# A change to a kernel

A Trainium2 kernel in Tile. Each change is traced through the code before it is run; then its result is given, and at the end why.

## The inputs

From the reference program:

~~~python
D_MODEL = 1024
BATCH = 1
SEQ = 1024
DEPTH = 1
DEC_BATCH = 1
DEC_SEQ = 2048
PAST_LEN = 128
N_META = 16
GRID_W = 64
EPS = 1e-6
NEG = -1e30
NA_HEADS = 8
NA_HEAD_DIM = 64
NA_WIDTH = NA_HEADS * NA_HEAD_DIM
NA_WIN_ROWS = 8
NA_WIN_COLS = 16
NA_QBLOCK = 16
NA_KCOLS = 32
ML_HEADS = 4
ML_HEAD_DIM = 128
ML_WIDTH = ML_HEADS * ML_HEAD_DIM
ML_CHUNK = 64
ML_CONV = 3
SPLITS = (NA_WIDTH, NA_WIDTH, NA_WIDTH, NA_WIDTH, 2 * ML_WIDTH, ML_WIDTH, ML_WIDTH, ML_WIDTH, 4 * ML_HEADS, 2 * D_MODEL)
N_IN = sum(SPLITS)
SPLIT_IDX = tuple(int(s) for s in np.cumsum(SPLITS)[:-1])
GATE_OFF = 4 * NA_WIDTH + 5 * ML_WIDTH
kernel_name = 'hybrid_na_mlstm_encoder'
_drawn_inputs = setup_inputs
def setup_inputs(seed: int = 0) -> dict:
    key = jax.random.key(seed)
    ks = jax.random.split(key, 16)
    f32 = jnp.float32
    nrm = jax.random.normal
    x_prompt = nrm(ks[0], (BATCH, SEQ, D_MODEL), f32)
    x_sample = nrm(ks[1], (DEC_BATCH, DEC_SEQ, D_MODEL), f32)
    meta_tokens = nrm(ks[2], (N_META, D_MODEL), f32)
    g_pre = 1.0 + 0.02 * nrm(ks[3], (DEPTH, D_MODEL), f32)
    w_in = nrm(ks[4], (DEPTH, D_MODEL, N_IN), f32) * (D_MODEL ** -0.5)
    b_in = 0.02 * nrm(ks[5], (DEPTH, N_IN), f32)
    fb = jnp.linspace(3.0, 6.0, ML_HEADS, dtype=f32)
    b_in = b_in.at[:, GATE_OFF + ML_HEADS:GATE_OFF + 2 * ML_HEADS].add(fb)
    b_in = b_in.at[:, GATE_OFF + 3 * ML_HEADS:GATE_OFF + 4 * ML_HEADS].add(fb)
    na_rpb = 0.1 * nrm(ks[6], (DEPTH, NA_HEADS, 2 * NA_WIN_ROWS - 1, 2 * NA_WIN_COLS - 1), f32)
    ml_conv_w = nrm(ks[7], (DEPTH, ML_CONV, 2 * ML_WIDTH), f32) * (ML_CONV ** -0.5)
    ml_head_g = 1.0 + 0.02 * nrm(ks[8], (DEPTH, ML_WIDTH), f32)
    w_a = nrm(ks[9], (DEPTH, NA_WIDTH, D_MODEL), f32) * (NA_WIDTH ** -0.5)
    w_b = nrm(ks[10], (DEPTH, ML_WIDTH, D_MODEL), f32) * (ML_WIDTH ** -0.5)
    w_out = nrm(ks[11], (DEPTH, D_MODEL, D_MODEL), f32) * (D_MODEL ** -0.5)
    g_post = 1.0 + 0.02 * nrm(ks[12], (DEPTH, D_MODEL), f32)
    return {'x_prompt': x_prompt, 'x_sample': x_sample, 'meta_tokens': meta_tokens, 'g_pre': g_pre,
            'w_in': w_in, 'b_in': b_in, 'na_rpb': na_rpb, 'ml_conv_w': ml_conv_w, 'ml_head_g': ml_head_g,
            'w_a': w_a, 'w_b': w_b, 'w_out': w_out, 'g_post': g_post}
def setup_inputs(seed=0):
    import zlib
    import numpy as np
    out = dict(_drawn_inputs(seed))
    spreads = {}
    factors = {'na_rpb': 17.943, 'ml_head_g': 13.156, 'g_post': 12.096}
    for name, (base, spread) in spreads.items():
        noise = np.random.default_rng([zlib.crc32(name.encode()), seed]).standard_normal(out[name].shape)
        drawn = base * np.exp(spread * noise) if base else spread * noise
        out[name] = __import__('jax').numpy.asarray(drawn.astype(out[name].dtype))
    for name, factor in factors.items():
        out[name] = (out[name] * factor).astype(out[name].dtype)
    return out
~~~

## The kernel

This version passes the check below. Parts that the changes do not touch are left out, as marked.

~~~python
from collections import deque
from contextlib import ExitStack
import numpy as np
import concourse.bass as bass
import concourse.tile as tile
from concourse import mybir
F32 = mybir.dt.float32
F32R = mybir.dt.float32r
I32 = mybir.dt.int32
AF = mybir.ActivationFunctionType
ALU = mybir.AluOpType
PSUM = bass.MemoryType.PSUM
DRAM = bass.MemoryType.DRAM
P = 128
TCARGS = dict(schedule_with_timeline_sim=True)
D = 1024
KT = D // P
NM = 16
NIN = 6672
TP, TS = 1024, 2048
SEQLEN = (TP, TS)
EPS = 1e-6
# ... lines 23 to 25 left out
C_MQ, C_MK, C_MV, C_MZ, C_MO, C_GA, C_GB = 2048, 2560, 3072, 3584, 4096, 4624, 5648
NB_FM = 52
RPB_BASE, RPB_W = 4 * 32 + 16, 15 * 32 + 16
HALF = 528
WU = 264
CB = 2
BL = CB * P
# ... lines 33 to 50 left out
def _consts():
# ... lines 52 to 59 left out
    R = 32
    for typ, tl in ((0, 0), (1, 1), (2, R // 8 - 1)):
        _, lo, n = _row_types(R)[tl]
        slots = list(range(lo, lo + n))
        slots = [None] + slots if typ == 2 else slots + [None]
        for si, row in enumerate(slots):
            for c0 in range(49):
                m = np.full(64, NEG, np.float32)
                if row is None:
# ... lines 69 to 72 left out
            for ir in range(8):
                r0 = min(max(tl * 8 + ir - 4, 0), R - 8)
                if row is not None and not r0 <= row < r0 + 8:
# ... lines 76 to 83 left out
        masks=masks.reshape(3, 64, 1024),
        tri=np.ascontiguousarray(tri.transpose(1, 0, 2)),
        trimask=np.ascontiguousarray(trimask.transpose(1, 0, 2)),
        eye=np.eye(P, dtype=np.float32),
    )
def _bc(ap, off, n, parts=P):
# ... lines 90 to 96 stand in the diff
        self.xs = []
        self.nu = 1
        self.i, self.o = ins, outs
        self.wreq, self.wraw, self.wrdy, self.wout = deque(), deque(), deque(), 0
        self.wseen, self.wkept, self.xkept = set(), {}, {}
        self.side = []
    def rsqrt8(self, pool, v, shape):
        nc = self.nc
        y = pool.tile(shape, F32, name="nwy", bufs=2)
        t = pool.tile(shape, F32, name="nwt", bufs=2)
        nc.vector.tensor_scalar(y.bitcast(I32), v.bitcast(I32), 1, None, op0=ALU.logical_shift_right)
        nc.vector.tensor_scalar(y.bitcast(I32), y.bitcast(I32), -1.0, MAGIC, op0=ALU.mult, op1=ALU.add)
        for n in range(3):
            nc.vector.scalar_tensor_tensor(t, y, 0.25 ** n, y, op0=ALU.mult, op1=ALU.mult)
            nc.vector.tensor_tensor(t, t, v, op=ALU.mult)
            nc.vector.scalar_tensor_tensor(y, t, 3.0, y, op0=ALU.subtract, op1=ALU.mult)
        return y
    def psum(self, tag, shape):
        return self.pp.tile(shape, F32, name=tag, tag=tag, bufs=BANKS[tag])
# ... lines 116 to 120 left out
    def setup(self, ctx):
        tc, nc, i = self.tc, self.nc, self.i
        self.cp = cp = ctx.enter_context(tc.tile_pool(name="cp", bufs=1))
        self.dp = dp = ctx.enter_context(tc.tile_pool(name="dp", bufs=1, space=DRAM))
        self.pp = ctx.enter_context(tc.tile_pool(name="pp", bufs=2, space=PSUM))
        self.ident = cp.tile([P, P], F32, name="ident")
        nc.sync.dma_start(self.ident, i["eye"])
        warm = cp.tile([P, 1], F32, name="warm")
        nc.gpsimd.memset(warm, 0.0)
        nc.scalar.activation(warm, warm, AF.Square)
    def gain(self, name):
        g = self.wp.tile([P, D], F32, name="gain", bufs=1)
        self.nc.sync.dma_start(g, _bc(self.i[name], 0, D))
        self.nc.vector.tensor_scalar(g, g, -0.125, None, op0=ALU.mult)
        return g
    def setup2(self):
        nc, i, cp, dp = self.nc, self.i, self.cp, self.dp
        self.bfm = cp.tile([P, NB_FM], F32, name="bfm")
        nc.sync.dma_start(self.bfm, i["b_fm"])
        self.bfh = cp.tile([P, NB_FM], F32, name="bfh")
        nc.vector.tensor_scalar(self.bfh, self.bfm, 0.5, None, op0=ALU.mult)
        self.bq8 = cp.tile([P, 4], F32, name="bq8")
        nc.vector.tensor_scalar(self.bq8, self.bfm[:, 0:4], 0.125, None, op0=ALU.mult)
        self.cw = cp.tile([P, 24], F32, name="cw")
# ... lines 145 to 150 stand in the diff
        self.NQ = [[t(f"nq{s}{p}", [P, SEQLEN[s]]) for p in range(4)] for s in range(2)]
        self.NK = [[t(f"nk{s}{p}", [P, SEQLEN[s]]) for p in range(4)] for s in range(2)]
        self.NZ = [[t(f"nz{s}{p}", [P, SEQLEN[s]]) for p in range(4)] for s in range(2)]
# ... lines 154 to 160 stand in the diff
        self.NV = [t(f"nv{s}", [8, SEQLEN[s] // 8, 512]) for s in range(2)]
        self.MV = [t(f"mv{s}", [NM + SEQLEN[s], 512]) for s in range(2)]
        self.SZ = [t(f"sz{s}", [SEQLEN[s], 512]) for s in range(2)]
        self.TO = [t(f"to{s}", [SEQLEN[s], 512]) for s in range(2)]
        self.GA = [t(f"gg{s}", [NM + SEQLEN[s], 16]) for s in range(2)]
        self.NKM = [t(f"nkm{p}", [P, 64]) for p in range(4)]
        self.NVM = t("nvm", [64, 512])
        self.UD = [[t(f"ud{s}{d}", [4 * (1 + SEQLEN[s] // P), P]) for d in range(2)] for s in range(2)]
    def wload(self):
        while self.wreq and sum(x[1] is not None for x in self.wraw) < 2:
            key, srcs, nk, w = self.wreq.popleft()
            raw = None
            if key not in self.wseen:
                self.wseen.add(key)
                raw = self.wp.tile([P, 4 * WU], F32, name="wraw", bufs=2)
                v = raw[:, :nk * w].rearrange("p (k c) -> p k c", k=nk)
                k = 0
                for s in srcs:
                    n = s.shape[0] // P
                    self.nc.sync.dma_start(v[:, k:k + n, :], s.rearrange("(k p) c -> p k c", p=P))
                    k += n
            self.wraw.append((key, raw, nk, w))
    def wpump(self):
        nc, wp = self.nc, self.wp
        self.wload()
        while self.wraw and self.wout < NBW:
            key, raw, nk, w = self.wraw.popleft()
            n = nk * w
            hi = wp.tile([P, 4 * WU], F32R, name="whi", bufs=NBW)
            lo = wp.tile([P, 4 * WU], F32R, name="wlo", bufs=NBW)
            if raw is None:
                for x, d in zip((hi, lo), self.wkept[key]):
                    nc.sync.dma_start(x[:, :n].bitcast(F32), d[:, :])
            else:
                nc.scalar.activation(hi[:, :n], raw[:, :n], AF.Copy)
                self.nu += 1
                eng = nc.vector if self.nu > 4 else nc.gpsimd
                eng.tensor_tensor(lo[:, :n], raw[:, :n], hi[:, :n].bitcast(F32), op=ALU.subtract)
                self.wkept[key] = []
                for x, part in ((hi, "h"), (lo, "l")):
                    d = self.dp.tile([P, n], F32, name=f"w{part}{len(self.wkept)}")
                    nc.sync.dma_start(d[:, :], x[:, :n].bitcast(F32))
                    self.wkept[key].append(d)
            self.wrdy.append([x[:, :n].rearrange("p (k c) -> p k c", k=nk) for x in (hi, lo)])
            self.wout += 1
            self.wload()
    def wtake(self, n):
        self.wpump()
        return [self.wrdy.popleft() for _ in range(n)]
    def wdone(self, n=1):
        self.wout -= n
        self.wpump()
    def build_half(self, s, t0, meta, res, tags=("pj",), xp=None, per=4):
        nc, wp = self.nc, self.wp
        if (s, t0) in self.xkept:
            yield
            yield "scaled"
            x = []
            for name, part in zip(("xh", "xl"), self.xkept[s, t0]):
                x.append(wp.tile([P, KT, HALF], F32R, name=name, bufs=2))
                for k in range(0, KT, 4):
                    nc.sync.dma_start(x[-1][:, k:k + 4, :512].bitcast(F32), part[:, k:k + 4, :])
                yield
            res.append(tuple(x))
# ... lines 225 to 234 left out
        for grp in js:
            xs = []
            for ap, n, col in grp:
                xr = (xp or wp).tile([P, D], F32, name="xr", bufs=5 if xp else 4)
                nc.sync.dma_start(xr[:n], ap)
                xs.append((xr, n, col))
# ... lines 241 to 258 left out
            for xr, n, col in xs:
                for e in range(2):
                    pt = self.psum(tags[cnt % len(tags)], [P, 4, P])
# ... lines 262 to 276 left out
    def fm_evac(self, col, s, t0, meta, chunks, ps):
        nc, wp = self.nc, self.wp
        bi = (col // P) if col < 4608 else 36 + (col - 4624) // P
        bias = self.bfm[:, bi:bi + 1]
        st = wp.tile([P, HALF], F32, name="st", bufs=4)
# ... lines 282 to 289 left out
                zb = wp.tile([P, HALF], F32, name="st", bufs=4)
# ... lines 291 to 297 left out
        if C_MQ <= col < C_MV:
            dst = (self.MQ if col < C_MK else self.MK)
            h = (col % 512) // P
            lo = 0 if meta else NM + t0
# ... lines 302 to 310 left out
        if meta and C_NK <= col < C_NV:
            km = wp.tile([P, 64], F32, name="km", bufs=1)
            nc.gpsimd.memset(km, 0.0)
            nc.gpsimd.tensor_copy(km[:, 8:24], st[:, :NM])
            nc.gpsimd.tensor_copy(km[:, 32:48], st[:, :NM])
            nc.sync.dma_start(self.NKM[(col % 512) // P][:, :], km)
    def fm_half(self, col, w, x, s, t0, meta, done=None):
        if not meta:
            chunks = [(0, 512)]
        elif C_MQ <= col < C_MV or C_NK <= col < C_NV:
# ... lines 321 to 324 left out
        for q, (c0, c1) in enumerate(chunks):
            p = self.psum("pj", [P, 512])
            ps.append(p)
            step = 2 if len(chunks) == 1 else 4
            for k in range(KT):
                self.mm3(p[:, :c1 - c0], w[0][:, k, :], w[1][:, k, :], x[0][:, k, c0:c1], x[1][:, k, c0:c1],
                         start=k == 0, stop=k == KT - 1)
                if k == KT - 1 and q == len(chunks) - 1:
                    if done:
                        done()
                    self.fm_evac(col, s, t0, meta, chunks, ps)
                if k % step == step - 1:
                    yield 3 * step * (C512 if step == 2 else C256)
    def tm_unit(self, col, halves, wd):
        nc, wp = self.nc, self.wp
# ... lines 340 to 350 stand in the diff
            todo += [(x, s, base + 2 * P * j, P, 2, t0 + 2 * P * j) for j in range(2)]
            if meta and not (C_MZ <= col < C_GA - wd):
                todo.append((x, s, 0, NM, 1, None))
        for j, (x, s, c, n, cnt, tok) in enumerate(todo):
            st = wp.tile([P, 2, WU], F32, name="stT", bufs=4)
            for a in range(cnt):
                p = self.psum("pj", [P, 512])
                o = p[:n, :wd]
                xs = slice(c + a * P, c + a * P + n)
# ... lines 360 to 371 left out
                nc.vector.tensor_tensor(st[:n, a, :wd], p[:n, :wd], bb[:n, :wd], op=ALU.add)
                if a == cnt - 1:
                    self.tm_store(col, wd, s, n, cnt, tok, st)
                yield 12 * C256
    def tm_store(self, col, wd, s, n, cnt, tok, st):
        nc, wp = self.nc, self.wp
        def rows(d, c0, c1, lo):
            return d[lo:lo + n * cnt, c0:c1].rearrange("(a p) c -> p a c", p=n)
        f = col % 512
        if C_MZ <= col < C_MO:
# ... lines 382 to 389 stand in the diff
            no = min(wd, 512 - c0)
            if wd > no:
                g = wd - no
                if tok is None:
                    for q in range(2):
                        nc.sync.dma_start(self.GA[q][0:NM, :], st[:n, 0, no:wd])
                else:
                    nc.sync.dma_start(rows(self.GA[s], 0, g, NM + tok), st[:, :, no:wd])
            if tok is not None:
                nc.scalar.activation(st[:, :, :no], st[:, :, :no], AF.Tanh, scale=0.5)
                nc.sync.dma_start(rows(self.TO[s], c0, c0 + no, tok), st[:, :, :no])
        elif col >= C_MV:
            if tok is None:
                for q in range(2):
                    nc.sync.dma_start(self.MV[q][0:NM, f:f + wd], st[:n, 0, :wd])
            else:
                nc.sync.dma_start(rows(self.MV[s], f, f + wd, NM + tok), st[:, :, :wd])
        else:
            if tok is None:
                for lo in (8, 32):
                    nc.sync.dma_start(self.NVM[lo:lo + NM, f:f + wd], st[:n, 0, :wd])
            else:
                for a in range(cnt):
                    for r in range(2):
                        row = (tok + a * P) // 64 + r
                        dst = self.NV[s][:, row * 8:row * 8 + 8, f:f + wd]
                        nc.sync.dma_start(dst, st[r * 64:r * 64 + 64, a, :wd])
# ... lines 417 to 426 left out
        for s, t0, cols in PLAN:
# ... lines 428 to 437 left out
    def spread(self, gen, chunks, until=None):
        steps = 22 if until is None else 12
        def side(last=False):
# ... lines 441 to 448 left out
    def group(self, s, t0, meta, cols, reuse, nxt):
# ... lines 450 to 452 left out
        for j, (kind, c) in enumerate(jobs):
# ... lines 454 to 458 left out
            for hf in range(2):
                side = None
                if j == 0 and hf == 0 and not reuse:
                    side = self.spread(self.build_half(*todo[1], self.xs), 15)
                elif last and nxt and nxt[0] == "f":
                    side = self.spread(self.yload(*nxt[1:]), 15) if hf else None
                elif last and nxt:
                    if hf == 0:
                        nres = []
                        nb = self.build_half(*nxt, nres)
                        side = self.spread(nb, 15, "scaled")
                    else:
                        side = self.spread(nb, 15)
# ... lines 472 to 485 left out
    def na(self, s, rts):
        tc, nc, i = self.tc, self.nc, self.i
        rows = _row_types(SEQLEN[s] // 64)
        with tc.tile_pool(name=f"na{s}{rts[0]}", bufs=1, side="right", reuse_waits="tile") as np_:
# ... lines 490 to 532 left out
    def na_bias(self, rows, heads, j):
        rt, pr, hh = heads[j]
        typ, _, nr = rows[rt]
# ... lines 536 to 538 left out
    def na_prep(self, np_, s, rows, heads, j):
        nc, i = self.nc, self.i
        rt, pr, hh = heads[j]
        typ, lo, nr = rows[rt]
        ns, h0 = nr + 1, hh * 64
        ms, rs = ((nr, 0), (nr, 0), (0, 1))[typ]
# ... lines 545 to 583 left out
    def na_scores(self, np_, unit, rows):
# ... lines 585 to 587 left out
        typ, _, nr = rows[rt]
        ns = nr + 1
        N, kc, g0 = ns * 32, KC0[cb], (5, 1, 0)[typ]
# ... lines 591 to 604 left out
    def na_scale(self, np_, unit):
        nc = self.nc
        pr_, sm, N = unit[3]
        nc.vector.reciprocal(sm, sm)
        nc.vector.tensor_scalar(pr_[:, :N], pr_[:, :N], sm, None, op0=ALU.mult)
    def na_turn(self, np_, unit, rows):
        nc = self.nc
        pr_, _, N = unit[3]
        ks = N // 4
        pt = self.psum("tr", [P, 4, P])
# ... lines 615 to 622 left out
        (stk, qb, kd, vt, yg, zt), (rt, pr, hh), cb, (_, _, N), pts = unit[:5]
# ... lines 624 to 638 left out
    def ml_gates(self, s, keep, mp, res):
        nc = self.nc
        T = SEQLEN[s]
# ... lines 642 to 660 left out
        nc.scalar.activation(fl(e), fl(e), AF.Exp, scale=-1.0)
# ... lines 662 to 672 left out
        def one(d):
# ... lines 674 to 682 left out
            pa = self.psum("sm", [P, 512])
# ... lines 684 to 690 left out
            end = P - 1 if d == 0 else 0
# ... lines 692 to 753 left out
    def conv_load(self, mp, src, c0, n, T):
        nc = self.nc
        L = NM + T
        raw = mp.tile([P, BL + 2], F32, name="raw", bufs=3)
# ... lines 758 to 764 left out
    def conv(self, mp, raw, h, is_k, n):
# ... lines 766 to 768 left out
        c = mp.tile([P, BL], F32, name="cv", bufs=1)
        nc.scalar.activation(c[:, :n], raw[:, 0:n], AF.Copy, scale=w[0])
        yield
        for j in (1, 2):
            nc.vector.scalar_tensor_tensor(c[:, :n], raw[:, j:j + n], w[j], c[:, :n], op0=ALU.mult, op1=ALU.add)
        th = mp.tile([P, BL], F32, name="th", bufs=1)
        nc.scalar.activation(th[:, :n], c[:, :n], AF.Tanh, scale=0.5 / (S_K if is_k else 0.5))
        yield th, c
    def ml(self, s):
        tc, nc = self.tc, self.nc
        T = SEQLEN[s]
        NB = T // BL
        with tc.tile_pool(name=f"mg{s}", bufs=1, side="right", reuse_waits="tile") as keep:
            with tc.tile_pool(name=f"mt{s}", bufs=1, side="right", reuse_waits="tile") as mp:
# ... lines 783 to 785 left out
                for j in range(CB):
                    nc.sync.dma_start(self.trim[:, :, j, :], self.i["trimask"])
                g = []
                yield from self.ml_gates(s, keep, mp, g)
            with tc.tile_pool(name=f"ml{s}", bufs=1, side="right", reuse_waits="tile") as mp:
                self.vas = [mp.tile([P, CB, 130], F32, name=f"va{j}") for j in range(3)]
# ... lines 792 to 803 stand in the diff
        self.vas = self.vas[1:] + [va]
        nc.sync.dma_start(va[:np_, :nch, 0:P],
                          self.MV[s][tok:tok + np_ * nch, h * P:(h + 1) * P].rearrange("(c p) f -> p c f", p=np_))
        return va
    def ml_states(self, mp, s, h, g, NB, sts):
        nc = self.nc
        seq = [(BL, NM + b * BL) for b in range(NB - 1, -1, -1)] + [(NM, 0)]
        N = len(seq)
        raws, vas, convs, kfs, vws = {}, {}, {}, {}, {}
        def load(i):
            if i < N:
                n, c0 = seq[i]
                raws[i] = self.conv_load(mp, self.MK[s][h], c0, n, SEQLEN[s])
                vas[i] = self.vload(mp, s, h, c0, min(n, P), max(1, n // P))
        def conv_a(i):
            if i < N:
                convs[i] = self.conv(mp, raws.pop(i), h, True, seq[i][0])
                next(convs[i])
        def conv_b(i):
            if i < N:
                n, c0 = seq[i]
                th, c = next(convs.pop(i))
                kf = mp.tile([P, BL], F32, name="kf", bufs=3)
                nc.vector.scalar_tensor_tensor(kf[:, :n], th[:, :n], 1.0, c[:, :n], op0=ALU.add, op1=ALU.mult)
                if c0:
                    nc.sync.dma_start(self.KF[s][h][:, c0 - NM:c0 - NM + n], kf[:, :n])
                kfs[i] = kf
        def vsplit(i):
            if i < N:
                n, c0 = seq[i]
                nch, np_ = max(1, n // P), min(n, P)
                va = vas.pop(i)
                vwh = mp.tile([P, CB, 2, 130], F32R, name="vwh", tag="bh", bufs=2)
                vwl = mp.tile([P, CB, 2, 130], F32R, name="vwl", tag="bl", bufs=2)
                for j in range(nch):
                    cc = (c0 - NM) // P + 1 + j if c0 else 0
# ... lines 840 to 853 left out
        for i in range(N):
# ... lines 855 to 857 left out
            kf = kfs.pop(i)
            pt = self.psum("tr", [P, 4, P])
# ... lines 860 to 864 left out
            nc.vector.tensor_tensor(ktl[:np_, :nch], pt[:np_, :nch], kth[:np_, :nch].bitcast(F32), op=ALU.subtract)
            load(i + 2)
            yield A_D
            conv_b(i + 1)
            vsplit(i + 1)
            yield A_D
            vwh, vwl = vws.pop(i)
            if not c0:
                pd = self.psum("sm", [P, 512])
                self.mm3(pd[:, :130], kth[:NM, 0, :], ktl[:NM, 0, :], vwh[:NM, 0, 0, :], vwl[:NM, 0, 0, :])
                nc.scalar.activation(sts[0][:, 0, 0:130], pd[:, :130], AF.Copy)
                yield A_D
                continue
            b = (c0 - NM) // BL
            if b == NB - 1:
                sts[b] = mp.tile([P, CB, 260], F32, name="st", bufs=NB)
                nc.gpsimd.memset(sts[b][:, CB - 1, 130:260], 0.0)
            if b:
                sts[b - 1] = mp.tile([P, CB, 260], F32, name="st", bufs=NB)
            for j in range(CB - 1, -1, -1):
                cc = b * CB + j
                pd = self.psum("sm", [P, 512])
                self.mm3(pd[:, :260], kth[:, j, :], ktl[:, j, :],
                         vwh[:, j].rearrange("p d c -> p (d c)"), vwl[:, j].rearrange("p d c -> p (d c)"))
                if cc + 1 < NB * CB:
                    nc.scalar.activation(sts[(cc + 1) // CB][:, (cc + 1) % CB, 0:130], pd[:, 0:130], AF.Copy)
                if cc > 0:
# ... lines 892 to 901 stand in the diff
                raws[b] = self.conv_load(mp, self.MQ[s][h], NM + t0, BL, SEQLEN[s])
                kfs[b] = kf = mp.tile([P, BL], F32, name="kf", bufs=3)
                nc.sync.dma_start(kf, self.KF[s][h][:, t0:t0 + BL])
                vas[b] = self.vload(mp, s, h, NM + t0, P, CB)
                ums[b] = []
                for d in range(2):
                    um = mp.tile([P, CB, P], F32, name="um", bufs=4)
                    ud = self.UD[s][d]
# ... lines 910 to 915 stand in the diff
                next(convs[b])
        def conv_b(b):
            if b < NB:
                convs[b] = next(convs[b])
        def conv_c(b):
            if b < NB:
                th, c = convs.pop(b)
                nc.vector.scalar_tensor_tensor(c, th, 1.0, c, op0=ALU.add, op1=ALU.mult)
                qh = mp.tile([P, CB, P], F32R, name="qh", bufs=2)
                ql = mp.tile([P, CB, P], F32R, name="ql", bufs=2)
                nc.scalar.activation(f2(qh), c, AF.Copy)
                nc.vector.tensor_tensor(f2(ql), c, f2(qh).bitcast(F32), op=ALU.subtract)
# ... lines 928 to 943 stand in the diff
                nc.vector.tensor_tensor(um, um, self.trim[:, d], op=ALU.add)
                for j in range(CB):
# ... lines 946 to 959 stand in the diff
        def scores(b):
            (kh, kl), (qh, ql) = kss.pop(b), qs[b]
            s0 = self.psum("sc", [P, 512])
            for j in range(CB):
                self.mm3(s0[:, j * P:(j + 1) * P], kh[:, j, :], kl[:, j, :], qh[:, j, :], ql[:, j, :])
            sh = mp.tile([P, 2, CB, P], F32R, name="sh", tag="bh", bufs=2)
            sl = mp.tile([P, 2, CB, P], F32R, name="sl", tag="bl", bufs=2)
            for d in range(2):
                um = ums[b][d]
                nc.vector.tensor_tensor(f2(um), f2(um), s0[:, :BL], op=ALU.mult)
                nc.scalar.activation(f2(sh[:, d]), f2(um), AF.Copy)
            shs[b] = sh, sl
        def scores_lo(b):
            sh, sl = shs[b]
            for d in range(2):
                nc.vector.tensor_tensor(f2(sl[:, d]), f2(ums[b][d]), f2(sh[:, d]).bitcast(F32), op=ALU.subtract)
        def back(b, j):
            sh, sl = shs[b]
            (vh, vl), (qh, ql) = vs[b], qs[b]
            cch, ccl = cs[b]
# ... lines 980 to 995 stand in the diff
            t0 = b * BL
            den = mp.tile([P, CB, 2], F32, name="den", bufs=2)
            nc.vector.scalar_tensor_tensor(den, num[:, :, :, 128], -1.0, num[:, :, :, 128], op0=ALU.mult, op1=ALU.max)
# ... lines 999 to 1009 stand in the diff
        yield A_A
        conv_a(0)
        load(1)
        yield A_A
        conv_b(0)
        kv(0)
        yield A_A
# ... lines 1017 to 1026 stand in the diff
            yield A_A
            if p >= 0:
                back(p, 0)
            if b < NB:
                scores_lo(b)
            yield A_A
            conv_b(b + 1)
            load(b + 2)
            yield A_A
            if p >= 0:
                back(p, 1)
            conv_c(b + 1)
            yield A_A
            kv(b + 1)
            decay(b + 1, 0)
            if p >= 0:
# ... lines 1043 to 1117 stand in the diff
        if not self.ready(s, b):
            return
        nc, fp, n = self.nc, self.wp, 512
        yh = fp.tile([P, KT, n], F32R, name="yh", tag="xh", bufs=2)
        yl = fp.tile([P, KT, n], F32R, name="yl", tag="xl", bufs=2)
        self.y = (s, b), yh, yl
        yr = {}
        for k in range(KT + 2):
            if k < KT:
                yr[k] = fp.tile([P, n], F32, name="yr", tag="st", bufs=4)
                nc.sync.dma_start(yr[k], self.YA[s][b][k][:, :] if k < 4 else self.YB[s][k - 4][:, b * n:(b + 1) * n])
            if k >= 2:
                nc.scalar.activation(yh[:, k - 2], yr[k - 2], AF.Copy)
                nc.vector.tensor_tensor(yl[:, k - 2], yr.pop(k - 2), yh[:, k - 2].bitcast(F32), op=ALU.subtract)
                yield
    def final(self, s, b, nxt):
        nc, fp, i = self.nc, self.wp, self.i
        n, t0 = 512, 512 * b
        if self.y is None or self.y[0] != (s, b):
            for _ in self.yload(s, b):
                pass
        _, yh, yl = self.y
        mh = fp.tile([P, KT, n], F32R, name="mh", tag="xh", bufs=2)
        ml = fp.tile([P, KT, n], F32R, name="mlo", tag="xl", bufs=2)
        tgs = {}
        def gates(ft):
            if ft < KT:
                tgs[ft] = []
                for br in range(2):
                    tg = fp.tile([P, n], F32, name="tg", tag="stT", bufs=4)
                    nc.sync.dma_start(tg, self.GT[s][8 * br + ft][:, t0:t0 + n])
                    tgs[ft].append(tg)
# ... lines 1150 to 1174 left out
        yt = [fp.tile([P, D], F32, name="yo", tag="xr", bufs=4) for _ in range(4)]
# ... lines 1176 to 1229 left out
    def final_out(self, s, t0, yt, ssq, a, b):
        nc, fp, i = self.nc, self.wp, self.i
        src, out = (i["x_prompt"], self.o[0]) if s == 0 else (i["x_sample"], self.o[1])
        todo = [(tt, slice(t0 + tt * P, t0 + tt * P + P), c) for tt in range(a, b) for c in (slice(0, 512), slice(512, D))]
        xr = []
        def load(j):
            if j < len(todo):
                x = fp.tile([P, 512], F32, name="xres", tag="st", bufs=4)
                nc.sync.dma_start(x, src[todo[j][1], todo[j][2]])
                xr.append(x)
        for j in range(3):
            load(j)
        yield
        sv = fp.tile([P, 4], F32, name="sv", bufs=2)
        nc.vector.tensor_reduce(sv[:, a:b], ssq[:, a:b], axis=mybir.AxisListType.X, op=ALU.add)
        nc.vector.tensor_scalar(sv[:, a:b], sv[:, a:b], 1.0 / D, 16.0 * EPS, op0=ALU.mult, op1=ALU.add)
        r = self.rsqrt8(fp, sv[:, a:b], [P, b - a])
        yield
        for j, (tt, rows, c) in enumerate(todo):
            y = yt[tt][:, c]
            nc.vector.scalar_tensor_tensor(y, y, r[:, tt - a:tt - a + 1], xr[j], op0=ALU.mult, op1=ALU.add)
            nc.sync.dma_start(out[rows, c], y)
            load(j + 3)
            yield
    def dense(self, ctx):
        tc, nc = self.tc, self.nc
        self.wp = ctx.enter_context(tc.tile_pool(name="wp", bufs=1, reuse_waits="tile"))
        self.requests()
        self.gpre = self.gain("g_pre")
        with tc.tile_pool(name="xp", bufs=1, side="right", reuse_waits="tile") as xp:
            b = self.build_half(0, 0, True, self.xs, ("pj", "tr", "sc", "sm"), xp, per=2)
            for j, _ in enumerate(b):
                if j == 3:
                    self.wload()
                if j == 7:
                    self.wpump()
        self.setup2()
        z = self.wp.tile([P, 64], F32, name="km", bufs=1)
        nc.gpsimd.memset(z, 0.0)
        for lo in (0, 24, 48, 56):
            nc.sync.dma_start(self.NVM[lo:lo + 8, :].rearrange("a (b c) -> (a b) c", c=64), z[0:64])
        self.y = self.fout = None
        meta, post = True, None
        for j, (s, t0, cols) in enumerate(PLAN):
            nxt = PLAN[j + 1] if j + 1 < len(PLAN) else None
            if s == "f":
                if post is None:
                    post = self.gpost = self.gain("g_post")
                while not self.ready(t0, cols):
                    yield True
                yield from self.final(t0, cols, nxt and (nxt if nxt[0] == "f" else nxt[:2] + (False,)))
# ... lines 1281 to 1284 left out
            yield from self.group(s, t0, meta, cols, same[0], nxt)
            meta = meta and same[1]
            self.done |= {(c, s, t0) for c in cols}
    def sparse(self):
        for kind, s, rts in STEPS:
            if kind == "ml":
                for t0 in range(0, SEQLEN[s], 1024):
                    yield ("m", s, t0)
                yield from self.ml(s)
            else:
                types = _row_types(SEQLEN[s] // 64)
# ... lines 1296 to 1300 left out
        self.done = set()
# ... lines 1302 to 1321 left out
def _layout(inputs):
# ... lines 1323 to 1332 left out
    out = dict(
# ... lines 1334 to 1336 left out
        head_g=c(a["ml_head_g"][0]), w_a=c(a["w_a"][0]), w_b=c(a["w_b"][0]), w_out=c(a["w_out"][0]),
# ... lines 1338 to 1352 left out
~~~

## The check

Each version is built for the chip and then run in the instruction-level simulator with its race detector on. The run must end, and the outputs must be finite and agree with the reference within bounds. A version can fail by a data race, a semaphore race, a deadlock, NaN or inf, wrong values, a read of memory that it has not written, or a refusal by the build. The simulator fills memory that was never written with NaN and refuses most reads of bytes that still belong to an earlier tile. Tile gives a tile its slot at its first write; tiles of one tag take their slots in the order in which the code first writes them, while other ready work may be reordered; a deadlock over slots is found when the kernel is built.

## Change 1, to the kernel above

~~~diff
--- before.py
+++ after.py
@@ -90,7 +90,7 @@
     return bass.AP(tensor=ap.tensor, offset=ap.offset + off, ap=[[0, parts], [1, n]])
 NBW = 4
 C512, C256 = 0.235, 0.12
-A_NA, A_D, A_A, A_N, A_G = 1.52, 1.63, 1.63, 1.85, 1.3
+A_NA, A_D, A_A, A_G = 1.52, 1.63, 1.9, 1.3
 class K:
     def __init__(self, tc, ins, outs):
         self.tc, self.nc = tc, tc.nc
@@ -145,6 +145,9 @@
         nc.sync.dma_start(self.cw, i["conv_fm"])
         nc.vector.tensor_scalar(self.cw[:, 0:12], self.cw[:, 0:12], 0.5, None, op0=ALU.mult)
         nc.vector.tensor_scalar(self.cw[:, 12:24], self.cw[:, 12:24], S_K, None, op0=ALU.mult)
+        self.hg = cp.tile([P, 4], F32, name="hg")
+        nc.sync.dma_start(self.hg, i["head_g"].rearrange("(h p) -> p h", p=P))
+        nc.vector.tensor_scalar(self.hg, self.hg, -0.125, None, op0=ALU.mult)
         self.ones = cp.tile([P, P], F32, name="ones")
         nc.gpsimd.memset(self.ones, 1.0)
         t = lambda n, s: dp.tile(s, F32, name=n)
@@ -154,7 +157,6 @@
         self.YA = [[[t(f"ya{s}{b}{p}", [P, 512]) for p in range(4)] for b in range(SEQLEN[s] // 512)] for s in range(2)]
         self.YB = [[t(f"yb{s}{p}", [P, SEQLEN[s]]) for p in range(4)] for s in range(2)]
         self.KF = [[t(f"kf{s}{p}", [P, SEQLEN[s]]) for p in range(4)] for s in range(2)]
-        self.H = [t(f"h{s}", [SEQLEN[s], 512]) for s in range(2)]
         self.MQ = [[t(f"mq{s}{p}", [P, NM + SEQLEN[s]]) for p in range(4)] for s in range(2)]
         self.MK = [[t(f"mk{s}{p}", [P, NM + SEQLEN[s]]) for p in range(4)] for s in range(2)]
         self.GT = [[t(f"gt{s}{p}", [P, SEQLEN[s]]) for p in range(16)] for s in range(2)]
@@ -340,11 +342,6 @@
         ws = self.wtake(2)
         bb = wp.tile([P, WU], F32, name="bb", bufs=2)
         nc.sync.dma_start(bb[:, :wd], _bc(self.i["b_in"], col, wd))
-        if C_MZ <= col < C_MO:
-            hg = wp.tile([P, 1, 256], F32, name="hgb", bufs=1)
-            nc.sync.dma_start(hg[:, 0, :], _bc(self.i["head_g"], col - C_MZ, wd))
-            nc.vector.tensor_scalar(hg, hg, -0.125, None, op0=ALU.mult)
-            self.hgt = hg
         todo = []
         for x, s, t0, meta in halves:
             base = NM if meta else 0
@@ -382,8 +379,6 @@
             th = wp.tile([P, 2, WU], F32, name="thT", bufs=1)
             nc.scalar.activation(th[:, :, :wd], st[:, :, :wd], AF.Tanh, scale=0.5)
             nc.vector.scalar_tensor_tensor(st[:, :, :wd], th[:, :, :wd], 1.0, st[:, :, :wd], op0=ALU.add, op1=ALU.mult)
-            for a in range(2):
-                nc.vector.tensor_tensor(st[:, a, :wd], st[:, a, :wd], self.hgt[:, 0, :], op=ALU.mult)
             nc.sync.dma_start(rows(self.SZ[s], f, f + wd, tok), st[:, :, :wd])
         elif col >= C_MO:
             c0 = col - C_MO
@@ -792,12 +787,24 @@
                 for va in self.vas:
                     nc.gpsimd.memset(va[:, :, 128:129], 1.0)
                     nc.gpsimd.memset(va[:, :, 129:130], 0.0)
+                norm = iter(())
                 for h in range(4):
                     sts = {}
-                    yield from self.ml_states(mp, s, h, g, NB, sts)
-                    yield from self.ml_outputs(mp, s, h, g, NB, sts)
-        with tc.tile_pool(name=f"mn{s}", bufs=1, side="right", reuse_waits="tile") as mp:
-            yield from self.ml_norm(mp, s)
+                    for cost in self.ml_states(mp, s, h, g, NB, sts):
+                        next(norm, None)
+                        yield cost
+                    norms = deque()
+                    for cost in self.ml_outputs(mp, s, h, g, NB, sts, norms):
+                        if next(norm, "end") == "end" and norms:
+                            norm = norms.popleft()
+                        yield cost
+                    if norms:
+                        for _ in norm:
+                            pass
+                        norm = norms.popleft()
+                for _ in norm:
+                    yield A_A
+        self.done.add(("ml", s))
     def vload(self, mp, s, h, tok, np_, nch):
         nc = self.nc
         va = self.vas[0]
@@ -892,10 +899,10 @@
                     nc.vector.scalar_tensor_tensor(sts[(cc - 1) // CB][:, (cc - 1) % CB, 130:260], sts[b][:, j, 130:260],
                                                    g[1]["f"][:, 1 + cc, h:h + 1], pd[:, 130:260], op0=ALU.mult, op1=ALU.add)
             yield A_D
-    def ml_outputs(self, mp, s, h, g, NB, sts):
+    def ml_outputs(self, mp, s, h, g, NB, sts, norms):
         nc = self.nc
         f2 = lambda x: x.rearrange("p c t -> p (c t)")
-        raws, kfs, vas, ums, convs, qs, kss, vs, shs, cs, nums = ({} for _ in range(11))
+        raws, kfs, vas, ums, convs, qs, kss, vs, shs, cs, nums, tzs, hbs = ({} for _ in range(13))
         def load(b):
             if b < NB:
                 t0 = b * BL
@@ -910,6 +917,11 @@
                     src = bass.AP(tensor=ud.tensor, offset=ud.offset + ((1 + b * CB) * 4 + h) * P, ap=[[0, P], [4 * P, CB], [1, P]])
                     nc.sync.dma_start(um, src)
                     ums[b].append(um)
+        def gates(b):
+            if b % 2:
+                tzs[b // 2] = [mp.tile([P, 4, P], F32, name=n, tag="tz", bufs=2) for n in ("tog", "szg")]
+                for x, d in zip(tzs[b // 2], (self.TO, self.SZ)):
+                    nc.sync.dma_start(x, d[s][(b - 1) * BL:(b + 1) * BL, h * P:(h + 1) * P].rearrange("(c p) f -> p c f", p=P))
         def conv_a(b):
             if b < NB:
                 convs[b] = self.conv(mp, raws.pop(b), h, False, BL)
@@ -928,16 +940,12 @@
                 qs[b] = qh, ql
         def kv(b):
             if b < NB:
-                kf, va = kfs.pop(b), vas.pop(b)
+                kf = kfs.pop(b)
                 kh = mp.tile([P, CB, P], F32R, name="kh", tag="kh", bufs=2)
                 kl = mp.tile([P, CB, P], F32R, name="kl", tag="kl", bufs=2)
                 nc.scalar.activation(f2(kh), kf, AF.Copy)
                 nc.vector.tensor_tensor(f2(kl), kf, f2(kh).bitcast(F32), op=ALU.subtract)
-                vh = mp.tile([P, CB, 130], F32R, name="vh", bufs=2)
-                vl = mp.tile([P, CB, 130], F32R, name="vl", bufs=2)
-                nc.scalar.activation(f2(vh), f2(va), AF.Copy)
-                nc.vector.tensor_tensor(f2(vl), f2(va), f2(vh).bitcast(F32), op=ALU.subtract)
-                kss[b], vs[b] = (kh, kl), (vh, vl)
+                kss[b] = kh, kl
         def decay(b, d):
             if b < NB:
                 um = ums[b][d]
@@ -946,14 +954,20 @@
                     nc.scalar.activation(um[:, j], um[:, j], AF.Exp, bias=g[d]["a"][:, 1 + b * CB + j, h:h + 1])
         def state(b):
             if b < NB:
+                va = vas.pop(b)
+                vh = mp.tile([P, CB, 130], F32R, name="vh", bufs=1)
+                vl = mp.tile([P, CB, 130], F32R, name="vl", bufs=1)
+                nc.scalar.activation(f2(vh), f2(va), AF.Copy)
+                nc.vector.tensor_tensor(f2(vl), f2(va), f2(vh).bitcast(F32), op=ALU.subtract)
+                vs[b] = vh, vl
                 for j in range(CB):
                     cc = b * CB + j
                     if cc:
                         prev = sts[(cc - 1) // CB][:, (cc - 1) % CB, 0:130]
                         now = sts[b][:, j, 0:130]
                         nc.vector.scalar_tensor_tensor(now, prev, g[0]["f"][:, cc, h:h + 1], now, op0=ALU.mult, op1=ALU.add)
-                cch = mp.tile([P, CB, 260], F32R, name="cch", bufs=2)
-                ccl = mp.tile([P, CB, 260], F32R, name="ccl", bufs=2)
+                cch = mp.tile([P, CB, 260], F32R, name="cch", bufs=1)
+                ccl = mp.tile([P, CB, 260], F32R, name="ccl", bufs=1)
                 nc.scalar.activation(f2(cch), f2(sts[b]), AF.Copy)
                 nc.vector.tensor_tensor(f2(ccl), f2(sts[b]), f2(cch).bitcast(F32), op=ALU.subtract)
                 cs[b] = cch, ccl
@@ -980,16 +994,16 @@
             cc = 1 + b * CB + j
             pi = self.psum("tr", [P, 512])
             self.mm3(pi[:, :260], qh[:, j, :], ql[:, j, :], cch[:, j], ccl[:, j])
-            tt = mp.tile([P, 2, 130], F32, name="tt", bufs=1)
+            if j == 0:
+                nums[b] = mp.tile([P, CB, 2, 130], F32, name="num", bufs=1)
+            num = nums[b]
             for d in range(2):
-                nc.scalar.activation(tt[:, d], pi[:, 130 * d:130 * d + 130], AF.Copy, scale=g[d]["e"][:, cc, h:h + 1])
+                nc.scalar.activation(num[:, j, d], pi[:, 130 * d:130 * d + 130], AF.Copy, scale=g[d]["e"][:, cc, h:h + 1])
             pa = self.psum("sm", [P, 512])
             for d in range(2):
                 self.mm3(pa[:, 130 * d:130 * d + 130], sh[:, d, j, :], sl[:, d, j, :], vh[:, j, :], vl[:, j, :])
-            if j == 0:
-                nums[b] = mp.tile([P, CB, 2, 130], F32, name="num", bufs=1)
-            num = nums[b]
-            nc.vector.tensor_tensor(num[:, j].rearrange("p d c -> p (d c)"), pa[:, :260], tt.rearrange("p d c -> p (d c)"), op=ALU.add)
+            nj = num[:, j].rearrange("p d c -> p (d c)")
+            nc.vector.tensor_tensor(nj, pa[:, :260], nj, op=ALU.add)
         def finish(b):
             num = nums.pop(b)
             cs.pop(b)
@@ -999,11 +1013,16 @@
             for d in range(2):
                 nc.vector.tensor_tensor(den[:, :, d], den[:, :, d], g[d]["em"][:, 1 + b * CB:1 + (b + 1) * CB, h], op=ALU.max)
             nc.vector.reciprocal(den, den)
-            hb = mp.tile([P, CB, P], F32, name="hb", bufs=2)
+            q, a = b // 2, CB * (b % 2)
+            if not a:
+                hbs[q] = mp.tile([P, 2 * CB, P], F32, name="hb", bufs=2)
+            hb = hbs[q]
             for j in range(CB):
-                nc.scalar.activation(hb[:, j], num[:, j, 0, 0:P], AF.Copy, scale=den[:, j, 0:1])
-                nc.vector.scalar_tensor_tensor(hb[:, j], num[:, j, 1, 0:P], den[:, j, 1:2], hb[:, j], op0=ALU.mult, op1=ALU.add)
-            nc.sync.dma_start(self.H[s][t0:t0 + BL, h * P:(h + 1) * P].rearrange("(c p) f -> p c f", p=P), hb)
+                o = hb[:, a + j]
+                nc.scalar.activation(o, num[:, j, 0, 0:P], AF.Copy, scale=den[:, j, 0:1])
+                nc.vector.scalar_tensor_tensor(o, num[:, j, 1, 0:P], den[:, j, 1:2], o, op0=ALU.mult, op1=ALU.add)
+            if a:
+                norms.append(self.ml_norm(mp, s, h, q, hbs.pop(q), tzs.pop(q)))
             for x in (shs, vs, qs, ums):
                 x.pop(b)
         load(0)
@@ -1017,10 +1036,11 @@
         conv_c(0)
         decay(0, 0)
         decay(0, 1)
-        state(0)
         yield A_A
         for b in range(NB + 1):
             p = b - 1
+            if p >= 0:
+                gates(p)
             if b < NB:
                 scores(b)
                 conv_a(b + 1)
@@ -1043,75 +1063,33 @@
                 finish(p)
             yield A_A
             decay(b + 1, 1)
-            state(b + 1)
+            state(b)
             yield A_A
-    def ml_norm(self, mp, s):
+    def ml_norm(self, mp, s, h, q, hb, tz):
         nc = self.nc
-        N = SEQLEN[s] // (2 * P)
-        ld, hs, rr = {}, {}, {}
-        def load(i):
-            if i < N:
-                ld[i] = []
-                for e in range(2):
-                    rows = slice((2 * i + e) * P, (2 * i + e + 1) * P)
-                    hb = mp.tile([P, 4, P], F32, name="hn", bufs=6)
-                    to = mp.tile([P, 4, P], F32, name="tog", bufs=4)
-                    sz = mp.tile([P, 4, P], F32, name="szg", bufs=4)
-                    for x, dr in ((hb, self.H), (to, self.TO), (sz, self.SZ)):
-                        nc.sync.dma_start(x.rearrange("p a b -> p (a b)"), dr[s][rows, :])
-                    ld[i].append((hb, to, sz))
-        def stats(i):
-            bs = mp.tile([P, 2, 4, 6], F32, name="bs", bufs=2)
-            mv = mp.tile([P, 2, 4, 2], F32, name="mv", bufs=2)
-            for e in range(2):
-                hb, to, _ = ld[i][e]
-                nc.vector.scalar_tensor_tensor(hb, to, 1.0, hb, op0=ALU.add, op1=ALU.mult)
-                for h in range(4):
-                    nc.vector.bn_stats(bs[:, e, h], hb[:, h])
-                for h in range(4):
-                    nc.vector.bn_aggr(mv[:, e, h], bs[:, e, h])
-                yield A_N
-            ve = mp.tile([P, 2, 4], F32, name="ve", bufs=2)
-            nc.vector.tensor_scalar(ve, mv[:, :, :, 1], 4.0 * EPS, None, op0=ALU.add)
-            rr[i] = mv, self.rsqrt8(mp, ve, [P, 2, 4])
-        def norm(i, e):
-            mv, r = rr[i]
-            hb, _, sz = ld[i][e]
-            for h in range(4):
-                nc.vector.tensor_scalar(hb[:, h], hb[:, h], mv[:, e, h, 0:1], r[:, e, h:h + 1], op0=ALU.subtract, op1=ALU.mult)
-            nc.vector.tensor_tensor(hb, hb, sz, op=ALU.mult)
-        def turn(i, e):
-            if i < 0:
-                return
-            hb = ld[i][e][0]
-            if e == 0:
-                rr[i] = mp.tile([P, 4, 2, P], F32, name="ybo", bufs=2)
-            yo = rr[i]
-            pt = self.psum("tr", [P, 4, P])
-            for h in range(4):
-                nc.tensor.transpose(pt[:, h, :], hb[:, h], self.ident)
-            nc.scalar.activation(yo[:, :, e, :], pt, AF.Copy)
-            if e:
-                for h in range(4):
-                    nc.sync.dma_start(self.YB[s][h][:, 2 * P * i:2 * P * (i + 1)], yo[:, h].rearrange("p a b -> p (a b)"))
-                ld.pop(i)
-                rr.pop(i)
-        load(0)
-        yield A_N
-        for i in range(N + 1):
-            if i < N:
-                load(i + 1)
-                yield from stats(i)
-                yield A_N
-            turn(i - 1, 0)
-            if i < N:
-                norm(i, 0)
-            yield A_N
-            turn(i - 1, 1)
-            if i < N:
-                norm(i, 1)
-            yield A_N
-        self.done.add(("ml", s))
+        to, sz = tz
+        nc.vector.scalar_tensor_tensor(hb, to, 1.0, hb, op0=ALU.add, op1=ALU.mult)
+        bs = mp.tile([P, 4, 6], F32, name="bs", bufs=1)
+        mv = mp.tile([P, 4, 2], F32, name="mv", bufs=1)
+        for j in range(4):
+            nc.vector.bn_stats(bs[:, j], hb[:, j])
+        for j in range(4):
+            nc.vector.bn_aggr(mv[:, j], bs[:, j])
+        yield
+        nc.vector.tensor_scalar(mv[:, :, 1], mv[:, :, 1], 4.0 * EPS, None, op0=ALU.add)
+        rs = self.rsqrt8(mp, mv[:, :, 1], [P, 4])
+        yield
+        for j in range(4):
+            nc.vector.tensor_scalar(hb[:, j], hb[:, j], mv[:, j, 0:1], rs[:, j:j + 1], op0=ALU.subtract, op1=ALU.mult)
+        nc.vector.tensor_tensor(hb, hb, sz, op=ALU.mult)
+        yield
+        yield
+        yield
+        pt = self.psum("tr", [P, 4, P])
+        for j in range(4):
+            nc.tensor.transpose(pt[:, j, :], hb[:, j], self.ident)
+        nc.scalar.activation(hb, pt, AF.Copy, scale=self.hg[:, h:h + 1])
+        nc.sync.dma_start(self.YB[s][h][:, 512 * q:512 * q + 512], hb.rearrange("p a b -> p (a b)"))
     def ready(self, s, b):
         return {("ml", s), ("na", s, b)} <= self.done
     def yload(self, s, b):
~~~

### Trace

1. The diff, in order.
 - Constants: `A_N` goes and `A_A` becomes 1.9.
 - `setup2`: new `hg` [128,4] in `cp`.
 - DRAM `H` goes.
 - `tm_unit` and `tm_store`: tile `hgb` and the multiply by head gain go.
 - `ml`: generators in `norms` are advanced between yields, the `mn` pool goes, and `done.add` moves.
 - `ml_outputs`: `gates` loads `tog` and `szg` under tag `tz`, bufs 2.
 - `kv` and `state`: `vh`/`vl` move to `state`, bufs 1; `cch`/`ccl` drop to bufs 1.
 - `back`: `tt` goes and `num` takes its place.
 - `finish`: `hb` grows to [128,4,128].
 - Main loop: `state(b+1)` becomes `state(b)`, and `state(0)` leaves the prologue.
 - `ml_norm`: rewritten for one head and 512 tokens.

2. `A_N`, `H` and `hgt`: every printed use goes with its definition. `A_A` is only a yielded cost. Lines 1302 to 1321, which consume costs, are left out.

3. `self.hg`: the DMA reads `i["head_g"].rearrange("(h p) -> p h", p=P)`, 512 values, so hg[p,h] = head_g[128h+p]. The destination is 4 contiguous floats per partition and the source step is 128 elements. The Trainium skill's DMA page calls a strided last dim one descriptor per element, a cost: 512 here, far below 65,535 per engine. Could a builder check on such a pattern object? No printed line settles it, so it stays a small risk. `setup2` runs before the PLAN loop, so `hg` is written before any head.

4. Sign and scale. `rsqrt8` computes (t-3)*y three times, giving -8 times the root. The old `hgt` carried -0.125; `hg` carries it now. Removing the multiply from `SZ` and putting `scale=self.hg[:, h:h + 1]` on the post-transpose copy multiplies feature p of head h, since after the transpose the partition is the feature. The factor appears once. EPS stays 4.0*EPS. Values agree.

5. `state` moved. Trip b=0: `scores(0)` uses `kss` and `qs` only, and the trip ends with `state(0)`. Trip b=1: `back(0,0)` and `back(0,1)` read `cs[0]` and `vs[0]`, `finish(0)` pops them, then `state(1)` writes the single slots of `cch`, `ccl`, `vh`, `vl`. Trip NB: `back(NB-1,·)` reads what `state(NB-1)` left, and `state(NB)` is guarded. Every reader of the old tile is emitted before the new first write, so one buffer makes no cycle. The forward recurrence still runs b=0,1,2… with `prev` already updated.

6. `vas` has three rotating tiles and its consumer is now later. In trip b, `load(b+2)` writes the tile that held b-1, consumed by `state(b-1)` at the end of trip b-1. Live are b, b+1, b+2: exactly three. Trip 0: 0, 1, 2. At a head change `state(NB-1)` has already popped the last one, and `ml_states` begins with nothing pending. `kf` is still popped in `kv`, with timing unchanged.

7. `back`: `num` (bufs 1) is first written at j=0 by ScalarE, both d; then VectorE adds `pa` from PSUM into `nj` in place, one PSUM input, as the PSUM page allows. `finish(b-1)` read the old `num` a trip earlier. `nj` covers the same 260 columns that both activations wrote. No unwritten byte is read.

8. The norm timeline. A trip has six yields. `finish(1)` runs in trip 2 before yield 5; at yield 5 the exhausted `norm` is replaced. Next 1 (stats, reads `to`) falls at yield 6 of trip 2. Next 2 (`rsqrt8`) and next 3 (reads `sz`) fall at yields 1 and 2 of trip 3. Nexts 4 and 5 emit nothing. Next 6 (transposes, copy, store) falls at yield 5 of trip 3. Does `gates(3)` at the top of trip 4 rewrite `tz` early? Both old tiles were last read by yield 2 of trip 3, so no.

9. `hb` (bufs 2): q=0 first written in trip 1, q=1 in trip 3 before q=0's end, q=2 in trip 5. At most two live. `bs`, `mv` (bufs 1) finish at next 3, long before the next generator at yield 6 of trip 4.

10. Last pair of a head: trip NB (4 or 8) appends at `finish(NB-1)`. The previous norm is finished at yield 5 of trip NB-1, so the pop is at yield 5 and next 1 at yield 6. `norms` is then empty. The remaining five nexts fall in the next head's `ml_states`, which yields at least two or three times in each of 5 or 9 steps. The last head drains by `for _ in norm: yield A_A` inside the pool, before `done.add`. `h` is bound at creation as an argument.

11. Addresses. q=b//2, a=2*(b%2): chunk a+j holds tokens 512q+128(a+j)+p. `gates` for odd b reads rows (b-1)*256 to (b+1)*256, which is 512q on, same split, columns of head h. `YB[s][h][:, 512q:512q+512]` receives chunk-major tokens. All match. Each tile of `YB` is covered by SEQLEN/512 stores.

12. Engines in `ml_norm`: four fp32 transposes fill [128,4,128] fp32 = 2048 bytes, one bank, with no accumulation across them. The copy overwrites `hb`, which the transposes read; it depends on all of `pt`, so they are complete. `mv[:, :, 1]` is a step-2 view bitcast at the same element size, legal for VectorE. The "tr" tile is allocated and consumed in one step, so the generator never holds a bank over a yield.

13. `TO` and `SZ` are now read during head 0, not after head 3. Who has emitted their stores? `sparse` yields ("m", s, t0) for all t0 before `ml`. `GA` is written by the second C_MO unit, and `ml_gates` needs it at once, so at least that unit precedes. Whether "m" also covers C_MZ lies in lines left out. The old `ml_norm` read `SZ` behind that same gate, with no other request printed.

14. Space in the ml pool: added 2048 (`hb`) + 4096 (`tz`) + 96 + 32 + about 64 = 6336; removed 1040 (`tt`) + 2080 (`vh`,`vl`) + 4160 (`cch`,`ccl`) = 7280. `hgb` frees 1024 against 16 for `hg`. It shrinks.

15. Weighing: slots, indices, signs and generator timing close. The riskiest new access is `gates` reading `SZ` early; among printed lines the ("m", s, t0) requests stand before it, with their coverage unseen. The strided `head_g` load is the lesser doubt. The forecast is a pass.

Verdict before the run: it passes the check (chance of passing: 80 in 100).

### Result

The version passed the check. It also gave the right result on a Trainium2 chip.

## Why change 1 passed

A near version was refused by the build:

~~~text
ValueError: Not enough space for pool "ml1" with 73.21875 kb per partition, max_allocated=0 in MemoryType.SB. There was 73.1875 kb per partition left
  Pool allocated at kernel.py:780
  line 1321, in kernel: build(tc, ins, outs)
  line 1292, in build: with ExitStack() as ctx, tc.manual_schedule(engines=engines):
~~~

From that version to this one (the hunks that bear on the fault; 5 others are left out):

~~~diff
--- before.py
+++ after.py
@@ -146,4 +146,7 @@
         nc.vector.tensor_scalar(self.cw[:, 0:12], self.cw[:, 0:12], 0.5, None, op0=ALU.mult)
         nc.vector.tensor_scalar(self.cw[:, 12:24], self.cw[:, 12:24], S_K, None, op0=ALU.mult)
+        self.hg = cp.tile([P, 4], F32, name="hg")
+        nc.sync.dma_start(self.hg, i["head_g"].rearrange("(h p) -> p h", p=P))
+        nc.vector.tensor_scalar(self.hg, self.hg, -0.125, None, op0=ALU.mult)
         self.ones = cp.tile([P, P], F32, name="ones")
         nc.gpsimd.memset(self.ones, 1.0)
@@ -166,26 +169,34 @@
         self.NVM = t("nvm", [64, 512])
         self.UD = [[t(f"ud{s}{d}", [4 * (1 + SEQLEN[s] // P), P]) for d in range(2)] for s in range(2)]
-    def wload(self, most=NBW):
+    def wload(self):
+        while self.wreq and sum(x[1] is not None for x in self.wraw) < 2:
+            key, srcs, nk, w = self.wreq.popleft()
+            raw = None
+            if key not in self.wseen:
+                self.wseen.add(key)
+                raw = self.wp.tile([P, 4 * WU], F32, name="wraw", bufs=2)
+                v = raw[:, :nk * w].rearrange("p (k c) -> p k c", k=nk)
+                k = 0
+                for s in srcs:
+                    n = s.shape[0] // P
+                    self.nc.sync.dma_start(v[:, k:k + n, :], s.rearrange("(k p) c -> p k c", p=P))
+                    k += n
+            self.wraw.append((key, raw, nk, w))
+    def wpump(self):
         nc, wp = self.nc, self.wp
-        while self.wreq and self.wout < most:
-            key, srcs, nk, w = self.wreq.popleft()
+        self.wload()
+        while self.wraw and self.wout < NBW:
+            key, raw, nk, w = self.wraw.popleft()
             n = nk * w
             hi = wp.tile([P, 4 * WU], F32R, name="whi", bufs=NBW)
             lo = wp.tile([P, 4 * WU], F32R, name="wlo", bufs=NBW)
-            if key in self.wkept:
+            if raw is None:
                 for x, d in zip((hi, lo), self.wkept[key]):
                     nc.sync.dma_start(x[:, :n].bitcast(F32), d[:, :])
             else:
-                raw = lo[:, :n].bitcast(F32)
-                v = raw.rearrange("p (k c) -> p k c", k=nk)
-                k = 0
-                for s in srcs:
-                    m = s.shape[0] // P
-                    nc.sync.dma_start(v[:, k:k + m, :], s.rearrange("(k p) c -> p k c", p=P))
-                    k += m
-                nc.scalar.activation(hi[:, :n], raw, AF.Copy)
+                nc.scalar.activation(hi[:, :n], raw[:, :n], AF.Copy)
                 self.nu += 1
                 eng = nc.vector if self.nu > 4 else nc.gpsimd
-                eng.tensor_tensor(lo[:, :n], raw, hi[:, :n].bitcast(F32), op=ALU.subtract)
+                eng.tensor_tensor(lo[:, :n], raw[:, :n], hi[:, :n].bitcast(F32), op=ALU.subtract)
                 self.wkept[key] = []
                 for x, part in ((hi, "h"), (lo, "l")):
@@ -331,9 +343,4 @@
         bb = wp.tile([P, WU], F32, name="bb", bufs=2)
         nc.sync.dma_start(bb[:, :wd], _bc(self.i["b_in"], col, wd))
-        if C_MZ <= col < C_MO:
-            hg = wp.tile([P, 1, 256], F32, name="hgb", bufs=1)
-            nc.sync.dma_start(hg[:, 0, :], _bc(self.i["head_g"], col - C_MZ, wd))
-            nc.vector.tensor_scalar(hg, hg, -0.125, None, op0=ALU.mult)
-            self.hgt = hg
         todo = []
         for x, s, t0, meta in halves:
@@ -913,5 +920,5 @@
         def gates(b):
             if b % 2:
-                tzs[b // 2] = [mp.tile([P, 4, P], F32, name=n, tag="tz", bufs=3) for n in ("tog", "szg")]
+                tzs[b // 2] = [mp.tile([P, 4, P], F32, name=n, tag="tz", bufs=2) for n in ("tog", "szg")]
                 for x, d in zip(tzs[b // 2], (self.TO, self.SZ)):
                     nc.sync.dma_start(x, d[s][(b - 1) * BL:(b + 1) * BL, h * P:(h + 1) * P].rearrange("(c p) f -> p c f", p=P))
@@ -934,14 +941,10 @@
         def kv(b):
             if b < NB:
-                kf, va = kfs.pop(b), vas.pop(b)
+                kf = kfs.pop(b)
                 kh = mp.tile([P, CB, P], F32R, name="kh", tag="kh", bufs=2)
                 kl = mp.tile([P, CB, P], F32R, name="kl", tag="kl", bufs=2)
                 nc.scalar.activation(f2(kh), kf, AF.Copy)
                 nc.vector.tensor_tensor(f2(kl), kf, f2(kh).bitcast(F32), op=ALU.subtract)
-                vh = mp.tile([P, CB, 130], F32R, name="vh", bufs=2)
-                vl = mp.tile([P, CB, 130], F32R, name="vl", bufs=2)
-                nc.scalar.activation(f2(vh), f2(va), AF.Copy)
-                nc.vector.tensor_tensor(f2(vl), f2(va), f2(vh).bitcast(F32), op=ALU.subtract)
-                kss[b], vs[b] = (kh, kl), (vh, vl)
+                kss[b] = kh, kl
         def decay(b, d):
             if b < NB:
@@ -952,4 +955,10 @@
         def state(b):
             if b < NB:
+                va = vas.pop(b)
+                vh = mp.tile([P, CB, 130], F32R, name="vh", bufs=1)
+                vl = mp.tile([P, CB, 130], F32R, name="vl", bufs=1)
+                nc.scalar.activation(f2(vh), f2(va), AF.Copy)
+                nc.vector.tensor_tensor(f2(vl), f2(va), f2(vh).bitcast(F32), op=ALU.subtract)
+                vs[b] = vh, vl
                 for j in range(CB):
                     cc = b * CB + j
@@ -958,6 +967,6 @@
                         now = sts[b][:, j, 0:130]
                         nc.vector.scalar_tensor_tensor(now, prev, g[0]["f"][:, cc, h:h + 1], now, op0=ALU.mult, op1=ALU.add)
-                cch = mp.tile([P, CB, 260], F32R, name="cch", bufs=2)
-                ccl = mp.tile([P, CB, 260], F32R, name="ccl", bufs=2)
+                cch = mp.tile([P, CB, 260], F32R, name="cch", bufs=1)
+                ccl = mp.tile([P, CB, 260], F32R, name="ccl", bufs=1)
                 nc.scalar.activation(f2(cch), f2(sts[b]), AF.Copy)
                 nc.vector.tensor_tensor(f2(ccl), f2(sts[b]), f2(cch).bitcast(F32), op=ALU.subtract)
@@ -986,14 +995,14 @@
             pi = self.psum("tr", [P, 512])
             self.mm3(pi[:, :260], qh[:, j, :], ql[:, j, :], cch[:, j], ccl[:, j])
-            tt = mp.tile([P, 2, 130], F32, name="tt", bufs=1)
+            if j == 0:
+                nums[b] = mp.tile([P, CB, 2, 130], F32, name="num", bufs=1)
+            num = nums[b]
             for d in range(2):
-                nc.scalar.activation(tt[:, d], pi[:, 130 * d:130 * d + 130], AF.Copy, scale=g[d]["e"][:, cc, h:h + 1])
+                nc.scalar.activation(num[:, j, d], pi[:, 130 * d:130 * d + 130], AF.Copy, scale=g[d]["e"][:, cc, h:h + 1])
             pa = self.psum("sm", [P, 512])
             for d in range(2):
                 self.mm3(pa[:, 130 * d:130 * d + 130], sh[:, d, j, :], sl[:, d, j, :], vh[:, j, :], vl[:, j, :])
-            if j == 0:
-                nums[b] = mp.tile([P, CB, 2, 130], F32, name="num", bufs=1)
-            num = nums[b]
-            nc.vector.tensor_tensor(num[:, j].rearrange("p d c -> p (d c)"), pa[:, :260], tt.rearrange("p d c -> p (d c)"), op=ALU.add)
+            nj = num[:, j].rearrange("p d c -> p (d c)")
+            nc.vector.tensor_tensor(nj, pa[:, :260], nj, op=ALU.add)
         def finish(b):
             num = nums.pop(b)
@@ -1028,5 +1037,4 @@
         decay(0, 0)
         decay(0, 1)
-        state(0)
         yield A_A
         for b in range(NB + 1):
@@ -1056,5 +1064,5 @@
             yield A_A
             decay(b + 1, 1)
-            state(b + 1)
+            state(b)
             yield A_A
     def ml_norm(self, mp, s, h, q, hb, tz):
@@ -1069,7 +1077,6 @@
             nc.vector.bn_aggr(mv[:, j], bs[:, j])
         yield
-        ve = mp.tile([P, 4], F32, name="ve", bufs=1)
-        nc.vector.tensor_scalar(ve, mv[:, :, 1], 4.0 * EPS, None, op0=ALU.add)
-        rs = self.rsqrt8(mp, ve, [P, 4])
+        nc.vector.tensor_scalar(mv[:, :, 1], mv[:, :, 1], 4.0 * EPS, None, op0=ALU.add)
+        rs = self.rsqrt8(mp, mv[:, :, 1], [P, 4])
         yield
         for j in range(4):
@@ -1082,7 +1089,6 @@
         for j in range(4):
             nc.tensor.transpose(pt[:, j, :], hb[:, j], self.ident)
-        yo = mp.tile([P, 4, P], F32, name="ybo", tag="tz", bufs=3)
-        nc.scalar.activation(yo, pt, AF.Copy)
-        nc.sync.dma_start(self.YB[s][h][:, 512 * q:512 * q + 512], yo.rearrange("p a b -> p (a b)"))
+        nc.scalar.activation(hb, pt, AF.Copy, scale=self.hg[:, h:h + 1])
+        nc.sync.dma_start(self.YB[s][h][:, 512 * q:512 * q + 512], hb.rearrange("p a b -> p (a b)"))
     def ready(self, s, b):
         return {("ml", s), ("na", s, b)} <= self.done
~~~

The tightest place is SBUF in pool "ml1". The near version needed 73.21875 kb with 73.1875 kb left, 32 bytes too many.

In that pool this version has `tag="tz", bufs=2` in place of 3, `bufs=1` in place of 2 for `vh`, `vl`, `cch` and `ccl`, and no `tt` or `ve`. With tiles padded to 32 bytes that is 2048 + 2112 + 4160 + 1056 + 32 = 9408 bytes fewer. `wraw` returns (2 × 4224 = 8448 bytes), `hgb` goes (1024) and `hg` takes 32, so the space left falls by 7456. That gives about 65,568 needed against 67,488 left. These sums are not run; the rule (a pool must fit what is left) is the message's.

The single buffers hold because `state(b)` now stands after `back(p, 0)`, `back(p, 1)` and `finish(p)` in a trip, so every reader of block b-1 is emitted before block b first writes `cch`, `ccl`, `vh` and `vl`. The single `tz` pair holds because `gates(3)` comes in trip 4, while `ml_norm` last reads `sz` at yield 2 of trip 3. The output is copied into `hb` and needs no `tz` slot.

The trace in hindsight. The forecast was right. Steps 5, 8, 9 and 14 decided it: late `state`, generator timing, `hb` lifetimes and space. Step 5 has one false detail: "`scores(0)` uses `kss` and `qs` only". It also reads `ums[b][d]`; that tile is filled by `load` and `decay` in the prologue, so nothing changes. Step 14's 6336 added and 7280 removed recount correctly without padding; with 32-byte padding they are about 6400 and 7328, still a shrink. It set no total against the space left.

Step 13 rested on left-out lines for what "m" covers. The result settles that doubt and step 3's on the strided `head_g` load, both on the chip too.

To carry over. When a change adds tiles to a nearly full pool and pays for them by cutting `bufs` to one, sum the padded bytes of both sides, then check that the last reader of each old tile is emitted before the next first write of its tag, generators advanced from outside included.
